# A change to a kernel

A Trainium2 kernel in raw Bass. Each change is traced through the code before it is run; then its result is given, and at the end why.

## The inputs

From the reference program:

~~~python
D_MODEL = 1024
BATCH = 1
SEQ = 256
DEPTH = 2
DEC_BATCH = 8
DEC_SEQ = 1
PAST_LEN = 2048
PAGE_SIZE = 128
D_MIX = D_MODEL
C_CONV = 3 * D_MIX // 8
C_POOL = D_MIX // 4
C_ATT = D_MIX - C_CONV - C_POOL
HEAD_DIM = 64
N_HEADS = C_ATT // HEAD_DIM
CONV_W = 31
POOL_WINDOWS = (2, 4, 8, 16)
N_POOL_GROUPS = 4
POOL_GC = C_POOL // N_POOL_GROUPS
POOL_BUF = 15
DILATIONS = (1, 4, 16)
KEYS_PER_PATTERN = 128
N_PAT = 3
SEG = KEYS_PER_PATTERN + 1
MAX_WINDOW = 2048
ROPE_THETA = 10000.0
EPS = 1e-6
Q_BLOCK = 64
D_IN = 3 * C_CONV + 2 * C_POOL + 4 * C_ATT
kernel_name = "hymba_conv_pool_dilated_decoder_step"
_drawn_inputs = setup_inputs
def setup_inputs(seed: int = 0) -> dict:
    key = jax.random.key(seed)
    ks = jax.random.split(key, 20)
    f32 = jnp.float32
    win_buf = min(MAX_WINDOW, PAST_LEN)
    n = lambda i, shape, s: s * jax.random.normal(ks[i], shape, f32)
    return {
        "x_prompt": n(0, (BATCH, SEQ, D_MODEL), 1.0),
        "x_sample": n(1, (DEC_BATCH, DEC_SEQ, D_MODEL), 1.0),
        "state_conv": n(2, (DEPTH, DEC_BATCH, CONV_W - 1, C_CONV), 0.5),
        "state_pool": n(3, (DEPTH, DEC_BATCH, POOL_BUF, C_POOL), 0.6),
        "cache_k_win": n(4, (DEPTH, DEC_BATCH, win_buf, N_HEADS, HEAD_DIM), 1.0),
        "cache_v_win": n(5, (DEPTH, DEC_BATCH, win_buf, N_HEADS, HEAD_DIM), 0.6),
        "norm_g": 1.0 + n(6, (DEPTH, D_MODEL), 0.05),
        "w_in": n(7, (DEPTH, D_MODEL, D_IN), D_MODEL ** -0.5),
        "conv_w": n(8, (DEPTH, CONV_W, C_CONV), CONV_W ** -0.5),
        "conv_b": n(9, (DEPTH, C_CONV), 0.02),
        "ln_g": 1.0 + n(10, (DEPTH, C_CONV), 0.05),
        "ln_b": n(11, (DEPTH, C_CONV), 0.02),
        "pool_w": n(12, (DEPTH, N_POOL_GROUPS, POOL_GC, POOL_GC), POOL_GC ** -0.5),
        "pool_scale": 1.0 + n(13, (DEPTH, C_POOL), 0.1),
        "q_norm_g": 1.0 + n(14, (DEPTH, HEAD_DIM), 0.05),
        "k_norm_g": 1.0 + n(15, (DEPTH, HEAD_DIM), 0.05),
        "w_out": n(16, (DEPTH, D_MIX, D_MODEL), 0.5 * D_MIX ** -0.5),
    }
def setup_inputs(seed=0):
    import zlib
    import numpy as np
    out = dict(_drawn_inputs(seed))
    spreads = {}
    factors = {'conv_b': 8.0, 'ln_g': 6.088, 'ln_b': 8.0, 'pool_scale': 3.163, 'q_norm_g': 21.592}
    for name, (base, spread) in spreads.items():
        noise = np.random.default_rng([zlib.crc32(name.encode()), seed]).standard_normal(out[name].shape)
        drawn = base * np.exp(spread * noise) if base else spread * noise
        out[name] = __import__('jax').numpy.asarray(drawn.astype(out[name].dtype))
    for name, factor in factors.items():
        out[name] = (out[name] * factor).astype(out[name].dtype)
    return out
~~~

## The kernel

This version passes the check below. Parts that the changes do not touch are left out, as marked.

~~~python
from contextlib import ExitStack
import numpy as np
import concourse.bass as bass
from concourse import mybir
F32 = mybir.dt.float32
ALU = mybir.AluOpType
ACT = mybir.ActivationFunctionType
AX = mybir.AxisListType
P = 128
DEPTH, D_MODEL, SEQ, NS, PAST = 2, 1024, 256, 8, 2048
C_CONV, C_POOL, C_ATT, HD = 384, 256, 384, 64
NH = C_ATT // HD
CONV_W, POOL_BUF, POOL_WINDOWS = 31, 15, (2, 4, 8, 16)
DILATIONS, KEYS = (1, 4, 16), 128
EPS = 1e-6
D_IN = 3 * C_CONV + 2 * C_POOL + 4 * C_ATT
T = SEQ + NS
KD = D_MODEL // P
CT, PT_, AT = C_CONV // P, C_POOL // P, C_ATT // P
TAIL = CONV_W - 1
PER_S = P // NS
PAIRS = NS // 2
SAMPLE_ORDER = [s + PAIRS * e for s in range(PAIRS) for e in range(2)]
SCALE = float(HD) ** -0.5
MASKED = -1e30
GATHER = []
# ... lines 27 to 31 left out
SLOTS = sum(g[2] for g in GATHER)
NEW = SLOTS
SCORE_CUTS = [(a, a + 4) for a in range(0, SLOTS, 4)]
COL = {}
_c = 0
for _n, _w in (("a_val", C_CONV), ("a_glu", C_CONV), ("a_gate", C_CONV), ("b_val", C_POOL), ("b_gate", C_POOL),
               ("q", C_ATT), ("k", C_ATT), ("v", C_ATT), ("c_gate", C_ATT)):
    COL[_n] = _c
    _c += _w
ROW_CW = 0
ROW_PS = CONV_W * CT
HALVED = ROW_PS + PT_
ROW_CB = HALVED
ROW_LG = ROW_CB + CT
ROW_LB = ROW_LG + CT
ROW_NG = ROW_LB + CT
ROW_QN = ROW_NG + KD
ROW_KN = ROW_QN + 1
ROWS = ROW_KN + 1
PROJ = []
for _t in range(CT):
    PROJ += [("a_val", _t, "w0", _t * P), ("a_glu", _t, "w0", C_CONV + _t * P)]
PROJ += [("a_gate", t, "w0", 2 * C_CONV + t * P) for t in range(CT)]
PROJ += [("q", t, "w1", t * P) for t in range(AT)]
PROJ += [("k", t, "w1", C_ATT + t * P) for t in range(AT)]
PROJ += [("v", t, "w1", 2 * C_ATT + t * P) for t in range(AT)]
PROJ += [("c_gate", t, "w0", 2 * C_CONV + t * P) for t in range(AT)]
PROJ += [("b_val", t, "w2", t * P) for t in range(PT_)]
PROJ += [("b_gate", t, "w2", C_POOL + t * P) for t in range(PT_)]
NPROJ = len(PROJ)
PIDX = {(g, t): n for n, (g, t, _, _) in enumerate(PROJ)}
GATES = [(g, t) for g, t, _, _ in PROJ if g in ("a_glu", "a_gate", "c_gate", "b_gate")]
GATE_USED = {"a_glu": "u_ok", "c_gate": "sig_c_ok", "a_gate": "sig_a_ok", "b_gate": "sig_b_ok"}
NGATES = len(GATES)
TANH_SET, LOG_SET = "exp_and_others", "natural_log_exp_and_others"
RING = 3
NRING = NPROJ + KD
assert NRING % RING == 0
CONV_TAPS = CONV_W * CT
# ... lines 71 to 73 left out
SV_CUTS = [(0, 8), (8, 16), (16, SLOTS + 1)]
_behind = {
# ... lines 76 to 83 left out
    21: [("probT", 4), ("score", 5), ("out", 3), ("ktok", 1), ("pnorm", 5)],
    22: [("probT", 5), "ln1", ("out", 4), ("out", 5), ("spv", 0), "pool"],
    23: ["ln2", "pool_ps", ("spv", 1), "ln3"],
    24: [("spv", 2), ("poolw", 0), ("poolw", 1), "spT"],
}
def taps_of(counts, done):
    left, out = list(counts), []
    while sum(left):
        t = max(range(CT), key=lambda i: (left[i] > 0, not (out and out[-1][1] == i), left[i]))
        out.append((done[t], t))
        done[t] += 1
        left[t] -= 1
    return out
SCHEDULE = ["par", "rms"]
TAPS = []
# ... lines 99 to 112 left out
TR = {}
# ... lines 114 to 117 left out
NTR = len(TR)
ST = {}
# ... lines 120 to 122 left out
NST = len(ST)
NRT = 2 * AT + PT_
TABLE_BEFORE = {("proj", 0): TANH_SET, ("norm", 0): LOG_SET, ("proj", PIDX[("c_gate", 0)]): TANH_SET,
                "ln2": LOG_SET, ("proj", PIDX[("b_gate", 0)]): TANH_SET, ("wout", 0): LOG_SET}
assert set(TABLE_BEFORE) <= set(SCHEDULE)
ACT_SCHEDULE = [_s for _s in SCHEDULE if _s != "ln2"]
ACT_SCHEDULE.insert(ACT_SCHEDULE.index(("proj", PIDX[("b_gate", 0)])), "ln2")
PIECE_ROWS = 3
HALF_ROWS = 1008
FAR_LO, FAR_STEP = GATHER[1][0], GATHER[1][1]
EVEN_ROWS = (FAR_LO - 1) // (16 * PIECE_ROWS) * 16 * PIECE_ROWS
ODD_PIECES = (FAR_LO - 1 - EVEN_ROWS) // PIECE_ROWS * PIECE_ROWS
COPIES = [("k", s, a, a + HALF_ROWS) for s in range(NS) for a in (0, HALF_ROWS)]
COPIES += [("v", s, a, b) for s in range(NS) for a, b in ((0, 768), (768, EVEN_ROWS), (FAR_LO, GATHER[0][0]))]
IN_FLIGHT = 16
assert DEPTH * len(COPIES) % IN_FLIGHT == 0
XROUNDS = 5
def sample_rows(s):
    first = 2 * PER_S * (s // 2) + s % 2
    return slice(first, first + 2 * PER_S - 1, 2)
def multiplicity(off):
    return sum((off >= 0) & (off % d == 0) & (off <= d * KEYS) for d in DILATIONS)
def constants():
# ... lines 146 to 148 left out
    pos = np.concatenate([np.arange(SEQ), np.full(NS, PAST)]).astype(f)
    ang = (pos[None, :] * inv[:, None]).astype(f)
    part = np.arange(P)
    cos, sin = np.cos(ang)[part % half].astype(f), np.sin(ang)[part % half].astype(f)
    ident = np.eye(P, dtype=f)
    heads = (part[:, None] // HD == part[None, :] // HD).astype(f)
    rot = np.zeros((P, P), f)
    for m in range(P):
        rot[m + half if m % HD < half else m - half, m] = -1.0 if m % HD < half else 1.0
    def log_of(c):
        return np.where(c > 0, np.log(np.maximum(c, 1)), MASKED).astype(f)
    i, j = part[:, None], np.arange(SEQ)[None, :]
    bias = np.concatenate([log_of(multiplicity(i - j[:, :P])), log_of(multiplicity(P + i - j))], axis=1)
    sample, a = 2 * (part // (2 * PER_S)) + part % 2, part[:, None] % (2 * PER_S) // 2
    offs = [PAST - (lo + d * (n * a + np.arange(n)[None, :])) for lo, d, n in GATHER]
    sbias = np.concatenate([log_of(multiplicity(o)) for o in offs]
                           + [log_of(np.where(a == 0, multiplicity(np.zeros_like(a)), 0))], axis=1)
    mask = (sample[:, None] == np.arange(NS)[None, :]).astype(f)
    win = np.array(POOL_WINDOWS)[np.stack([part // 64, 2 + part // 64], axis=1)]
    first = np.minimum(np.arange(POOL_BUF + 1)[None, None, :] + 1, win[:, :, None])
    inv_cnt = (f(1.0) / first.astype(f)).astype(f).reshape(P, -1)
    inv_win = (f(1.0) / win.astype(f)).astype(f)
    eps = np.full((P, 1), EPS, f)
    parts = dict(ident=ident, eps=eps, heads=heads, rot=rot, cos=cos, sin=sin, bias=bias,
                 sbias=sbias, mask=mask, inv_cnt=inv_cnt, inv_win=inv_win)
    at, n = {}, 0
# ... lines 175 to 178 left out
def trunk_program(nc, ins, const, const_at, outs):
    (y_prompt, y_sample, o_conv_p, o_pool_p, o_k_p, o_v_p, o_conv_s, o_pool_s, o_k_s, o_v_s) = outs
    with ExitStack() as ctx:
        def sb(name, shape):
            return ctx.enter_context(nc.sbuf_tensor(name, shape, F32))
        def bank(name):
            return ctx.enter_context(nc.psum_tensor(name, [P, 512], F32))
        def sem(name):
            return ctx.enter_context(nc.semaphore(name))
        cst = sb("cst", [P, const.shape[1]])
        C = {name: cst[:, a:b] for name, (a, b) in const_at.items()}
        ones = sb("ones", [P, P])
        w0 = sb("w0", [P, KD, 3 * C_CONV])
        w1 = sb("w1", [P, KD, 3 * C_ATT])
        w2 = sb("w2", [P, KD, 2 * C_POOL])
        wbuf = {"w0": w0, "w1": w1, "w2": w2}
        kv = sb("kv", [P, SLOTS, C_ATT])
        x_tok = kv[:, :, :].rearrange("p a b -> p (a b)")
# ... lines 197 to 202 left out
        qk = sb("qk", [P, 2 * AT, T])
        x_sum = sb("x_sum", [P, 3])
        diagonal = qk[:, 0, :]
        r_h = sb("r_h", [P, T])
        sqg = sb("sqg", [P, 4, T])
# ... lines 208 to 258 left out
        S = {}
        for name, n in dict(
                par_in=10 * 16, st_in=2 * 16, pw_in=4 * 16, q_in=16, v_w_in=16, b_in=16, c_in=16,
                a_val_in=16, a_gate_in=16, wo_in=16, k_in=3 * NS * 16, v_in=3 * NS * 16,
                v_near_out=NS * 16, v_far_out=NS * 16, v_out=16, k_out=16, new_out=4 * 16, tail_out=4 * 16, state_out=2 * 16,
                pj_full=NRING, pj_free0=NRING // RING, pj_free1=NRING // RING, pj_free2=NRING // RING,
# ... lines 265 to 273 left out
            per[name] = n
        early_in, const_in, x_in = sem("early_in"), sem("const_in"), sem("x_in")
        squared, diagonal_ok = sem("squared"), sem("diagonal_ok")
        bulk_out, y_out = sem("bulk_out"), sem("y_out")
        copy_out = [sem(f"copy_out{i}") for i in range(IN_FLIGHT)]
        zeroed, x_turned, x_copied = sem("zeroed"), sem("x_turned"), sem("x_copied")
        y_turned, y_copied, y_half_copied = sem("y_turned"), sem("y_copied"), sem("y_half_copied")
        dve_done = sem("dve_done")
        block = ctx.enter_context(nc.Block())
        START = ("pj_free0", "pj_free1", "pj_free2", "tr_free", "rt_free", "sc_free", "o_free")
        first = {name: 1 for name in START}
        def nth(l, name, n):
            return l * per[name] + n + first.get(name, 0)
        cache = {"k": ins["cache_k_win"], "v": ins["cache_v_win"]}
        @block.sync
        def _(sp):
            def one(name, l):
                return ins[name][bass.ds(l, 1)]
            def gather(kind, l, name, used=None):
                at = 0
                for lo, d, n in GATHER:
                    if used is not None:
                        last = next(i for i, (a, b) in enumerate(SCORE_CUTS) if b >= at + n)
                        sp.wait_ge(S[used], nth(l, used, last + 1))
                    for s in SAMPLE_ORDER:
                        rows = one(f"cache_{kind}_win", l)[:, s, lo:lo + d * n * PER_S]
                        rows = rows.rearrange("o (a b e) h d -> (o a) b e (h d)", a=PER_S, e=d)[:, :, 0, :]
                        sp.dma_start(kv[sample_rows(s), at:at + n, :], rows).then_inc(S[name], 16)
                    at += n
            def put_back_values(l):
                out = o_v_s[bass.ds(l, 1)]
                at = 0
                for (lo, d, n), name in zip(GATHER, ("v_near_out", "v_far_out")):
                    for s in SAMPLE_ORDER:
                        rows = out[:, s, lo - 1:lo - 1 + d * n * PER_S]
                        rows = rows.rearrange("o (a b e) h d -> (o a) b e (h d)", a=PER_S, e=d)[:, :, 0, :]
                        sp.dma_start(rows, kv[sample_rows(s), at:at + n, :]).then_inc(S[name], 16)
                    at += n
            def weights(l, buf, at, w_name, c0, n, name):
                sp.dma_start(buf[:, :, at:at + n],
                             one(w_name, l)[:, :, c0:c0 + n].rearrange("o (k p) n -> p (o k) n", p=P))\
                    .then_inc(S[name], 16)
            def params(l):
                sp.wait_ge(S["tr_full"], nth(l - 1, "tr_full", TR["par"] + 1))
                for r0, name, pat in ((ROW_CW, "conv_w", "o w (t c) -> (o w t) c"), (ROW_CB, "conv_b", "o (t c) -> (o t) c"),
                                      (ROW_LG, "ln_g", "o (t c) -> (o t) c"), (ROW_LB, "ln_b", "o (t c) -> (o t) c"),
                                      (ROW_PS, "pool_scale", "o (t c) -> (o t) c"), (ROW_NG, "norm_g", "o (t c) -> (o t) c")):
                    src = one(name, l).rearrange(pat, c=P)
                    sp.dma_start(prow[r0:r0 + src.shape[0], :], src).then_inc(S["par_in"], 16)
                for r0, name in ((ROW_QN, "q_norm_g"), (ROW_KN, "k_norm_g")):
                    for h in range(2):
                        sp.dma_start(prow[r0:r0 + 1, h * HD:(h + 1) * HD], one(name, l)).then_inc(S["par_in"], 16)
            def states(l):
                sp.wait_ge(S["tr_full"], nth(l - 1, "tr_full", TR["st1"] + 1))
                sp.dma_start(st_conv[:, :, :], one("state_conv", l).rearrange("o (r s) w c -> (o s w) r c", r=2)
                             ).then_inc(S["st_in"], 16)
                sp.dma_start(st_pool[:, :], one("state_pool", l).rearrange("o s w c -> (o s w) c")).then_inc(S["st_in"], 16)
            early = const_at["eps"][1]
            sp.dma_start(x_tok[:, 0:2 * D_MODEL].rearrange("p (r d) -> p r d", r=2),
                         ins["x_prompt"].rearrange("b (r p) d -> p (b r) d", p=P)).then_inc(x_in, 16)
            sp.dma_start(x_tok[0:NS, 2 * D_MODEL:3 * D_MODEL],
                         ins["x_sample"].rearrange("s t d -> (s t) d")).then_inc(x_in, 16)
            sp.dma_start(cst[:, 0:early], const[:, 0:early]).then_inc(early_in, 16)
            weights(0, w0, 0, "w_in", COL["a_val"], 2 * C_CONV, "a_val_in")
            sp.dma_start(cst[:, early:], const[:, early:]).then_inc(const_in, 16)
            for l in range(DEPTH):
                if l == 0:
                    weights(l, w0, 2 * C_CONV, "w_in", COL["a_gate"], C_CONV, "a_gate_in")
                sp.wait_ge(zeroed, 1)
                if l > 0:
                    sp.wait_ge(S["rt_full"], nth(l, "rt_full", 0))
                for g in range(len(POOL_WINDOWS)):
                    r = 64 * (g % 2)
                    sp.dma_start(pw[r:r + 64, g // 2, r:r + 64], one("pool_w", l)[:, g].rearrange("o c d -> (o c) d"))\
                        .then_inc(S["pw_in"], 16)
                sp.wait_ge(x_copied, XROUNDS)
                if l > 0:
                    sp.wait_ge(S["sc_full"], nth(l - 1, "sc_full", NH + 1))
                    for name in ("v_near_out", "v_far_out"):
                        sp.wait_ge(S[name], nth(l - 1, name, per[name]))
                gather("k", l, "k_in")
                if l > 0:
                    sp.wait_ge(S["pj_full"], nth(l - 1, "pj_full", NPROJ))
                weights(l, w2, 0, "w_in", COL["b_val"], 2 * C_POOL, "b_in")
                gather("v", l, "v_in", "ks_used")
                if l < DEPTH - 1:
                    sp.wait_ge(S["pj_full"], nth(l, "pj_full", PIDX[("a_glu", CT - 1)] + 1))
                    weights(l + 1, w0, 0, "w_in", COL["a_val"], 2 * C_CONV, "a_val_in")
                for name, out, keep in (("state_conv", o_conv_s, TAIL - 1), ("state_pool", o_pool_s, POOL_BUF - 1)):
                    sp.dma_start(out[bass.ds(l, 1), :, 0:keep].rearrange("o s w c -> (o s) (w c)").rearrange("s (e x) -> e s x", e=16),
                                 one(name, l)[:, :, 1:keep + 1].rearrange("o s w c -> (o s) (w c)").rearrange("s (e x) -> e s x", e=16))\
                        .then_inc(S["state_out"], 16)
                if l < DEPTH - 1:
                    sp.wait_ge(S["pj_full"], nth(l, "pj_full", PIDX[("c_gate", AT - 1)] + 1))
                    weights(l + 1, w0, 2 * C_CONV, "w_in", COL["a_gate"], C_CONV, "a_gate_in")
                    params(l + 1)
                    states(l + 1)
                sp.wait_ge(S["v_in"], nth(l, "v_in", per["v_in"]))
                put_back_values(l)
            y_rows = y_prompt.rearrange("b (r p) d -> r p (b d)", p=P)
            sp.wait_ge(y_copied, 1)
            sp.dma_start(y_rows[0][:, 0:512], x_tok[:, 0:512]).then_inc(y_out, 16)
            sp.wait_ge(y_copied, 2)
            sp.dma_start(y_rows[1][:, 0:512], x_tok[:, D_MODEL:D_MODEL + 512]).then_inc(y_out, 16)
            sp.wait_ge(y_copied, 4)
            sp.dma_start(y_rows[0][:, 512:], x_tok[:, 512:D_MODEL]).then_inc(y_out, 16)
            sp.wait_ge(y_half_copied, 1)
            sp.dma_start(y_rows[1][:, 512:], x_tok[:, D_MODEL + 512:2 * D_MODEL]).then_inc(y_out, 16)
            sp.wait_ge(y_copied, 5)
            sp.dma_start(y_sample.rearrange("s t d -> (s t) d"), x_tok[0:NS, 2 * D_MODEL:3 * D_MODEL]).then_inc(y_out, 16)
            sp.wait_ge(bulk_out, 16 * 3)
            for i in range(IN_FLIGHT):
                sp.wait_ge(copy_out[i], 16 * DEPTH * len(COPIES) // IN_FLIGHT)
            for name in ("v_near_out", "v_far_out", "v_out", "k_out", "new_out", "tail_out", "state_out"):
                sp.wait_ge(S[name], DEPTH * per[name])
            sp.wait_ge(y_out, 80)
        @block.gpsimd
        def _(pool):
            for name in START:
                pool.sem_inc(S[name], 1)
            pool.wait_ge(x_in, 32)
            for l in reversed(range(DEPTH)):
                for i, (kind, s, a, b) in enumerate(COPIES):
                    n = (DEPTH - 1 - l) * len(COPIES) + i
                    cache, out = (ins["cache_k_win"], o_k_s) if kind == "k" else (ins["cache_v_win"], o_v_s)
                    if a < FAR_LO or kind == "k":
                        dst = out[l, s, a:b].rearrange("(c e r) h d -> c e (r h d)", c=16, r=PIECE_ROWS)
                        src = cache[l, s, a + 1:b + 1].rearrange("(c e r) h d -> c e (r h d)", c=16, r=PIECE_ROWS)
                    else:
                        dst = out[l, s, a:b].rearrange("(c e f) h d -> c e (f h d)", c=16, f=FAR_STEP)[:, :, 0:PIECE_ROWS * C_ATT]
                        src = cache[l, s, a:b].rearrange("(c e f) h d -> c e (f h d)", c=16, f=FAR_STEP)[:, :, C_ATT:FAR_STEP * C_ATT]
                    pool.dma_start(dst, src, max_dma_last_dim=PIECE_ROWS * C_ATT * 4).then_inc(copy_out[n % IN_FLIGHT], 16)
            cache, out = (t.rearrange("l s t h d -> (l s) (t h d)") for t in (ins["cache_k_win"], o_k_s))
            pool.dma_start(out[:, 2 * HALF_ROWS * C_ATT:(PAST - 1) * C_ATT],
                           cache[:, (2 * HALF_ROWS + 1) * C_ATT:]).then_inc(bulk_out, 16)
            cache, out = (t.rearrange("l s t h d -> (l s) (t h d)") for t in (ins["cache_v_win"], o_v_s))
            for a, b in ((EVEN_ROWS, EVEN_ROWS + ODD_PIECES), (EVEN_ROWS + ODD_PIECES, FAR_LO - 1)):
                pool.dma_start(out[:, a * C_ATT:b * C_ATT], cache[:, (a + 1) * C_ATT:(b + 1) * C_ATT],
                               max_dma_last_dim=PIECE_ROWS * C_ATT * 4).then_inc(bulk_out, 16)
        @block.tensor
        def _(pe):
            def turn(out, in_, rows):
                return nc.tensor.transpose(out, in_, C["ident"][0:rows, 0:rows])
            pe.wait_ge(early_in, 16)
            pe.wait_ge(x_in, 32)
            for u in range(XROUNDS):
                if u >= 2:
                    pe.wait_ge(x_copied, u - 1)
                out = (psc, po)[u % 2]
                if u < 4:
                    r, k0 = u // 2, 4 * (u % 2)
                    for k in range(4):
                        col = r * D_MODEL + (k0 + k) * P
                        last = turn(out[:, k * P:(k + 1) * P], x_tok[:, col:col + P], P)
                else:
# ... lines 429 to 432 left out
            def turn_y(k):
                pe.wait_ge(S["xT_ok"], nth(DEPTH - 1, "xT_ok", k + 1))
                half, c = k // 4, slice(k % 4 * P, k % 4 * P + P)
                turn(y_banks[half][0][:, c], xT[:, k, 0:P], P)
                turn(y_banks[half][1][:, c], xT[:, k, P:SEQ], P)
                if k == 4:
                    pe.wait_ge(y_copied, 3)
                last = turn(ptr[0:NS, c], xT[:, k, SEQ:T], P)
                if k % 4 == 3:
                    last.then_inc(y_turned, 1)
            def sum_squares(k):
                return nc.tensor.matmul(ps[:, 0:T], ones[:, :], hT[:, k, :], start=(k == 0), stop=(k == KD - 1))
            pe.wait_ge(diagonal_ok, 1)
            nc.tensor.matmul(ps[:, 0:P], ones[:, :], diagonal[:, 0:P], start=True, stop=True)
            nc.tensor.matmul(ps[:, P:SEQ], ones[:, :], diagonal[:, P:SEQ], start=True, stop=True)
            nc.tensor.matmul(ps[:, SEQ:T], ones[0:NS, :], diagonal[0:NS, SEQ:T], start=True, stop=True).then_inc(S["st_full"], 1)
            for l in range(DEPTH):
                def tr_use(step):
                    pe.wait_ge(S["tr_free"], nth(l, "tr_free", TR[step]))
                for step in SCHEDULE:
# ... lines 453 to 472 left out
                    elif kind == "proj":
                        n = step[1]
                        group, t, buf, col = PROJ[n]
                        if t == 0:
# ... lines 477 to 482 left out
                            elif group in ("q", "c_gate", "b_val"):
                                loaded = {"q": "q_in", "c_gate": "c_in", "b_val": "b_in"}[group]
                                pe.wait_ge(S[loaded], nth(l, loaded, 16))
                        pe.wait_ge(S[f"pj_free{n % RING}"], nth(l, f"pj_free{n % RING}", n // RING))
# ... lines 487 to 604 left out
                    elif kind == "wout":
# ... lines 606 to 610 left out
                        for k in range(KD):
# ... lines 612 to 616 left out
                            if m == 0 and k == CT:
                                pe.wait_ge(S["mix_b"], nth(l, "mix_b", PT_))
                            last = nc.tensor.matmul(pj[n % RING][:, 0:T], w1[:, k, m * P:(m + 1) * P], mix[:, k, :],
                                                    start=(k == 0), stop=(k == KD - 1))
                        last.then_inc(S["pj_full"], 1)
# ... lines 622 to 629 left out
                            if m >= 1:
                                pe.wait_ge(S["xsq"], nth(l, "xsq", m))
                                sum_squares(m - 1)
                            if m == KD - 1:
                                pe.wait_ge(S["xsq"], nth(l, "xsq", KD))
                                sum_squares(m).then_inc(S["st_full"], 1)
        @block.scalar
        def _(act):
            A = nc.scalar.activation
            nc.scalar.preload_act_table_set(LOG_SET)
            for r0, name, pat in ((ROW_CW, "conv_w", "o w (t c) -> (o w t) c"), (ROW_CB, "conv_b", "o (t c) -> (o t) c"),
                                  (ROW_LG, "ln_g", "o (t c) -> (o t) c"), (ROW_LB, "ln_b", "o (t c) -> (o t) c"),
                                  (ROW_PS, "pool_scale", "o (t c) -> (o t) c"), (ROW_NG, "norm_g", "o (t c) -> (o t) c")):
                src = ins[name][bass.ds(0, 1)].rearrange(pat, c=P)
                act.dma_start(prow[r0:r0 + src.shape[0], :], src).then_inc(S["par_in"], 16)
            for r0, name in ((ROW_QN, "q_norm_g"), (ROW_KN, "k_norm_g")):
                for h in range(2):
                    act.dma_start(prow[r0:r0 + 1, h * HD:(h + 1) * HD], ins[name][bass.ds(0, 1)]).then_inc(S["par_in"], 16)
            act.wait_ge(x_in, 32)
            act.wait_ge(early_in, 16)
            unused = hT[:, :, :].rearrange("p k c -> p (k c)")
            for r in range(2):
                A(unused[:, r * D_MODEL:(r + 1) * D_MODEL], x_tok[:, r * D_MODEL:(r + 1) * D_MODEL], ACT.Square,
                  accum_out=x_sum[:, r:r + 1])
            A(mix[0:NS, :, :].rearrange("p k c -> p (k c)")[:, 0:D_MODEL], x_tok[0:NS, 2 * D_MODEL:3 * D_MODEL], ACT.Square,
              accum_out=x_sum[0:NS, 2:3]).then_inc(squared, 1)
            act.wait_ge(squared, 1)
            def weights(l, buf, at, w_name, c0, n, name):
                act.dma_start(buf[:, :, at:at + n],
                              ins[w_name][bass.ds(l, 1)][:, :, c0:c0 + n].rearrange("o (k p) n -> p (o k) n", p=P))\
                    .then_inc(S[name], 16)
            act.dma_start(st_conv[:, :, :], ins["state_conv"][bass.ds(0, 1)].rearrange("o (r s) w c -> (o s w) r c", r=2)
                          ).then_inc(S["st_in"], 16)
            act.dma_start(st_pool[:, :], ins["state_pool"][bass.ds(0, 1)].rearrange("o s w c -> (o s w) c")).then_inc(S["st_in"], 16)
            act.wait_ge(S["a_val_in"], 16)
            weights(0, w1, 0, "w_in", COL["q"], 3 * C_ATT, "q_in")
            for l in range(DEPTH):
                def rsqrt_of(dst, src, scale, free_n, ok_sem, n):
                    A(dst, src, ACT.Ln, scale=scale, bias=C["eps"]).then_inc(S["st_free"], 1)
                    act.wait_ge(S["st_free"], nth(l, "st_free", free_n))
                    A(dst, dst, ACT.Exp, scale=-0.5).then_inc(S[ok_sem], 1)
                    act.wait_ge(S[ok_sem], nth(l, ok_sem, n))
                for step in ACT_SCHEDULE:
                    kind = step[0] if isinstance(step, tuple) else step
                    if step in TABLE_BEFORE:
                        nc.scalar.preload_act_table_set(TABLE_BEFORE[step])
                    if kind == "st0":
                        act.wait_ge(S["tr_full"], nth(l, "tr_full", TR[step] + 1))
                        A(u_smp[:, 0:2, :, 0:TAIL], ptr[:, 0:480].rearrange("p (t s w) -> p t s w", t=2, s=NS), ACT.Copy,
                          scale=2.0).then_inc(S["tr_free"], 1)
                        act.wait_ge(S["tr_free"], nth(l, "tr_free", TR[step] + 1))
                    elif kind == "st1":
                        act.wait_ge(S["tr_full"], nth(l, "tr_full", TR[step] + 1))
                        A(u_smp[:, 2, :, 0:TAIL], ptr[:, 0:240].rearrange("p (s w) -> p s w", s=NS), ACT.Copy, scale=2.0)
                        nc.scalar.copy(p_smp[:, :, :, 0:POOL_BUF],
                                            ptr[:, 240:480].rearrange("p (t s w) -> p t s w", t=2, s=NS)).then_inc(S["tr_free"], 1)
                        act.wait_ge(S["tr_free"], nth(l, "tr_free", TR[step] + 1))
                    elif kind == "rms":
                        act.wait_ge(S["st_full"], nth(l, "st_full", ST[step] + 1))
                        rsqrt_of(r_h[:, :], ps[:, 0:T], 1.0 / D_MODEL, ST[step] + 1, "r_h_ok", 1)
                    elif kind == "proj":
                        n = step[1]
                        group, t, _, _ = PROJ[n]
                        src = pj[n % RING][:, 0:T]
                        free = S[f"pj_free{n % RING}"]
                        act.wait_ge(S["pj_full"], nth(l, "pj_full", n + 1))
                        if group in "qk":
                            i = n - PIDX[("q", 0)]
                            if i >= 2:
                                act.wait_ge(S["qk_ok"], nth(l, "qk_ok", i - 1))
                            A(sq[:, i % 2, :], src, ACT.Square)
                            gain = par[:, ROW_QN:ROW_QN + 1] if group == "q" else par[:, ROW_KN:ROW_KN + 1]
                            if i == 0:
                                act.wait_ge(S["tr_free"], nth(l, "tr_free", TR["par"] + 1))
                            A(qg[:, i % 2, :], src, ACT.Copy, scale=gain).then_inc(S["qk_raw"], 1)
                            act.wait_ge(S["qk_raw"], nth(l, "qk_raw", i + 1))
                            act.sem_inc(free, 1)
                        elif group == "v":
                            nc.scalar.copy(vT[:, t, :], src).then_inc(S["v_raw"], 1)
                            act.wait_ge(S["v_raw"], nth(l, "v_raw", t + 1))
                            act.sem_inc(free, 1)
                            if t == AT - 1:
                                weights(l, w1, 0, "w_out", 0, D_MODEL, "wo_in")
                        elif (group, t) in GATES:
                            e = GATES.index((group, t))
                            if e >= 2:
                                g2, t2 = GATES[e - 2]
                                act.wait_ge(S[GATE_USED[g2]], nth(l, GATE_USED[g2], t2 + 1))
                            A(ex[:, e % 2, :], src, ACT.Tanh, scale=0.5).then_inc(S["sig_ok"], 1)
                            act.wait_ge(S["sig_ok"], nth(l, "sig_ok", e + 1))
                            if group == "a_glu":
                                act.sem_inc(free, 1)
                            if (group, t) == ("a_gate", CT - 1):
                                weights(l, w0, 2 * C_CONV, "w_in", COL["c_gate"], C_ATT, "c_in")
                        elif group == "b_val":
                            nc.scalar.copy(p_ext[:, t, POOL_BUF:], src[:, 0:SEQ])
# ... lines 726 to 743 left out
                    elif kind in ("rep_q", "rep_k", "rep_v"):
# ... lines 745 to 754 left out
                        for t in range(AT):
                            last = nc.scalar.copy(rep[:, t, :].rearrange("p (q a r) -> p q a r", q=PAIRS, r=2),
                                                  src[:, t, SEQ:T].rearrange("p (q r) -> p q r", r=2)[:, :, None, :]
                                                  .to_broadcast([P, PAIRS, PER_S, 2]))
                        last.then_inc(S["rep_ok"], 1)
# ... lines 760 to 790 left out
                    elif kind in ("conv_p", "conv_s", "pool_ps"):
                        if kind == "conv_p" and l > 0:
                            act.wait_ge(S["tail_out"], l * per["tail_out"])
                        copies = {"conv_p": ((t_conv_p, ptr[0:TAIL, 0:C_CONV], o_conv_p, None),),
                                  "conv_s": ((t_conv_s, ptr[0:NS, 0:C_CONV], o_conv_s, TAIL - 1),),
                                  "pool_ps": ((t_pool_p, ptr[0:POOL_BUF, 0:C_POOL], o_pool_p, None),
                                              (t_pool_s, ptr[0:NS, C_POOL:2 * C_POOL], o_pool_s, POOL_BUF - 1))}[kind]
                        act.wait_ge(S["tr_full"], nth(l, "tr_full", TR[step] + 1))
# ... lines 799 to 802 left out
                        for dst, _, out, row in copies:
                            o = out[bass.ds(l, 1)].rearrange("l b w c -> (l b w) c") if row is None else \
                                out[bass.ds(l, 1), :, row].rearrange("l s c -> (l s) c")
                            act.dma_start(o, dst[:, :]).then_inc(S["tail_out"], 16)
# ... lines 807 to 815 left out
                        A(lns, yc[:, :, :], ACT.Tanh, scale=0.5).then_inc(S["ztanh"], 1)
                        act.wait_ge(S["ztanh"], nth(l, "ztanh", 1))
                    elif kind == "wout":
                        m = step[1]
                        if l == DEPTH - 1:
                            continue
                        act.wait_ge(S["xT_ok"], nth(l, "xT_ok", m + 1))
                        A(hT[:, m, :], xT[:, m, :], ACT.Square).then_inc(S["xsq"], 1)
                        if l + 1 < DEPTH and m == 5:
                            act.wait_ge(S["pj_full"], nth(l, "pj_full", NPROJ + 6))
                            weights(l + 1, w1, 0, "w_in", COL["q"], 2 * C_ATT, "q_in")
                        if l + 1 < DEPTH and m == KD - 1:
                            act.wait_ge(S["pj_full"], nth(l, "pj_full", NRING))
                            weights(l + 1, w1, 2 * C_ATT, "w_in", COL["v"], C_ATT, "v_w_in")
                        if m == KD - 1:
                            act.wait_ge(S["xsq"], nth(l, "xsq", KD))
            for name in ("v_near_out", "v_far_out"):
                act.wait_ge(S[name], DEPTH * per[name])
            act.wait_ge(y_turned, 1)
            for r in range(2):
                nc.scalar.copy(x_tok[:, r * D_MODEL:r * D_MODEL + 512], y_banks[0][r][:, :]).then_inc(y_copied, 1)
            nc.scalar.copy(x_tok[0:NS, 2 * D_MODEL:2 * D_MODEL + 512], ptr[0:NS, :]).then_inc(y_copied, 1)
            act.wait_ge(y_turned, 2)
            nc.scalar.copy(x_tok[:, 512:D_MODEL], y_banks[1][0][:, :]).then_inc(y_copied, 1)
            nc.scalar.copy(x_tok[0:NS, 2 * D_MODEL + 512:3 * D_MODEL], ptr[0:NS, :]).then_inc(y_copied, 1)
        @block.vector
        def _(dve):
            V = nc.vector
            V.memset(ones[:, :], 1.0)
            V.memset(u_ext[:, :, 0:TAIL], 0.0)
            V.memset(p_ext[:, :, 0:POOL_BUF], 0.0)
            V.memset(mx[:, :, :], 0.0)
            V.memset(pw[:, :, :], 0.0).then_inc(zeroed, 1)
            dve.wait_ge(zeroed, 1)
            dve.wait_ge(early_in, 16)
            dve.wait_ge(squared, 1)
            for r in range(2):
                V.tensor_scalar(diagonal[:, r * P:(r + 1) * P], C["ident"], x_sum[:, r:r + 1], None, ALU.mult)
            V.tensor_scalar(diagonal[0:NS, SEQ:T], C["ident"][0:NS, 0:NS], x_sum[0:NS, 2:3], None, ALU.mult).then_inc(diagonal_ok, 1)
            dve.wait_ge(diagonal_ok, 1)
            for u in range(XROUNDS):
                dve.wait_ge(x_turned, u + 1)
                src = (psc, po)[u % 2]
                if u < 4:
                    r, k0 = u // 2, 4 * (u % 2)
                    V.tensor_copy(xT[:, k0:k0 + 4, r * P:(r + 1) * P], src[:, :].rearrange("p (k c) -> p k c", k=4))\
                        .then_inc(x_copied, 1)
                else:
                    V.tensor_copy(xT[:, :, SEQ:T], src[:, 0:KD * NS].rearrange("p (k c) -> p k c", k=KD)).then_inc(x_copied, 1)
            dve.wait_ge(x_copied, XROUNDS)
            for l in range(DEPTH):
                chain = [0]
                def link(ins):
                    chain[0] += 1
                    ins.then_inc(dve_done, 1)
                    dve.wait_ge(dve_done, l * DVE_LINKS + chain[0])
                def sigmoid(group, t):
                    e = GATES.index((group, t))
                    dve.wait_ge(S["sig_ok"], nth(l, "sig_ok", e + 1))
                    return ex[:, e % 2, :]
                for step in SCHEDULE:
                    kind = step[0] if isinstance(step, tuple) else step
                    if kind == "par":
                        dve.wait_ge(S["tr_full"], nth(l, "tr_full", TR[step] + 1))
                        V.tensor_scalar(par[:, 0:HALVED], ptr[:, 0:HALVED], 0.5, None, ALU.mult)
                        V.tensor_copy(par[:, HALVED:], ptr[:, HALVED:ROWS]).then_inc(S["tr_free"], 1)
                        dve.wait_ge(S["tr_free"], nth(l, "tr_free", TR[step] + 1))
                    elif kind == "rms":
                        dve.wait_ge(S["r_h_ok"], nth(l, "r_h_ok", 1))
                        for k in range(KD):
                            V.scalar_tensor_tensor(out=hT[:, k, :], in0=xT[:, k, :], scalar=par[:, ROW_NG + k:ROW_NG + k + 1],
                                                   in1=r_h[:, :], op0=ALU.mult, op1=ALU.mult).then_inc(S["h_ok"], 1)
                        dve.wait_ge(S["h_ok"], nth(l, "h_ok", KD))
                    elif kind == "norm":
                        i = step[1]
                        if l == 0 and i == 0:
                            dve.wait_ge(const_in, 16)
                        dve.wait_ge(S["qk_raw"], nth(l, "qk_raw", i + 1))
                        V.tensor_tensor(roped[:, :], qg[:, i % 2, :], C["cos"], ALU.mult)
                        dve.wait_ge(S["rt_full"], nth(l, "rt_full", i + 1))
                        V.tensor_tensor(ropes[:, :], prt[:, 0:T], C["sin"], ALU.mult).then_inc(S["rt_free"], 1)
                        dve.wait_ge(S["rt_free"], nth(l, "rt_free", i + 1))
                        link(V.tensor_tensor(roped[:, :], roped[:, :], ropes[:, :], ALU.add))
                        dve.wait_ge(S["qk_r"], nth(l, "qk_r", i + 1))
                        V.tensor_tensor(qk[:, i, :], roped[:, :], r_qk[:, i % 2, :], ALU.mult).then_inc(S["qk_ok"], 1)
# ... lines 901 to 937 left out
                    elif kind == "pnorm":
                        h = step[1]
                        dve.wait_ge(S["p_raw"], nth(l, "p_raw", h + 1))
                        link(V.reciprocal(rl[:, h % 2, :], lsum[:, h % 2, :]))
                        V.tensor_scalar(sc[:, h % 2, 0:P], sc[:, h % 2, 0:P], rl[:, h % 2, 0:1], None, ALU.mult)
                        V.tensor_scalar(sc[:, h % 2, P:3 * P], sc[:, h % 2, P:3 * P], rl[:, h % 2, 1:2], None, ALU.mult).then_inc(S["p_ok"], 1)
                        dve.wait_ge(S["p_ok"], nth(l, "p_ok", h + 1))
                    elif kind == "out":
# ... lines 946 to 954 left out
                    elif kind == "sscore":
                        i = step[1]
                        a, b = SCORE_CUTS[i]
                        if i == 0:
                            dve.wait_ge(S["k_in"], nth(l, "k_in", per["k_in"]))
                            dve.wait_ge(S["tr_free"], nth(l, "tr_free", TR["qb"] + 1))
                        V.tensor_tensor(kv[:, a:b, :], kv[:, a:b, :], qb[:, None, :].to_broadcast([P, b - a, C_ATT]),
                                        ALU.mult).then_inc(S["kprod_ok"], 1)
                        dve.wait_ge(S["kprod_ok"], nth(l, "kprod_ok", i + 1))
# ... lines 964 to 970 left out
                    elif kind == "ssoft0":
                        link(V.scalar_tensor_tensor(out=ssc[:, :, :], in0=ssc[:, :, :], scalar=SCALE,
                                                    in1=C["sbias"][:, :, None].to_broadcast([P, SLOTS + 1, NH]),
                                                    op0=ALU.mult, op1=ALU.add))
                        link(V.tensor_reduce(mx[:, 0, 0:NH], ssc[:, :, :].rearrange("p j h -> p h j"), AX.X, ALU.max))
                        link(V.transpose(mx[:, 1, :], mx[:, 0, :]))
                        link(V.tensor_reduce(mx2[:, :], mx[:, 1, :].rearrange("p (a g) -> p g a", g=2), AX.X, ALU.max))
                        link(V.tensor_copy(mx[:, 2, :].rearrange("p (a g) -> p a g", g=2), mx2[:, None, :].to_broadcast([P, PER_S, 2])))
                        link(V.transpose(mx[:, 3, :], mx[:, 2, :]))
                        V.tensor_tensor(ssc[:, :, :], ssc[:, :, :], mx[:, 3, None, 0:NH].to_broadcast([P, SLOTS + 1, NH]),
                                             ALU.subtract).then_inc(S["ssub"], 1)
                        dve.wait_ge(S["ssub"], nth(l, "ssub", 1))
                    elif kind == "ssoft1":
                        dve.wait_ge(S["sexp"], nth(l, "sexp", 1))
                        link(V.tensor_tensor(spm[:, :, :],
                                             spr[:, :, :].rearrange("p j h -> p (j h)")[:, :, None].to_broadcast([P, (SLOTS + 1) * NH, NS]),
                                             C["mask"][:, None, :].to_broadcast([P, (SLOTS + 1) * NH, NS]), ALU.mult))
                        V.tensor_reduce(spsum[:, :], spm[:, :, :].rearrange("p (j h) s -> p (h s) j", h=NH), AX.X, ALU.add).then_inc(S["spm_ok"], 1)
                        dve.wait_ge(S["spm_ok"], nth(l, "spm_ok", 1))
                    elif step == ("spv", len(SV_CUTS) - 1):
                        dve.wait_ge(S["sc_full"], nth(l, "sc_full", NH + 1))
                        rows = NH * NS
                        link(V.reciprocal(srl[:, :], psc[0:rows, C_ATT:C_ATT + 1]))
                        V.tensor_scalar(so[0:rows, :], psc[0:rows, 0:C_ATT], srl[:, :], None, ALU.mult).then_inc(S["so_ok"], 1)
                        dve.wait_ge(S["so_ok"], nth(l, "so_ok", 1))
                        dve.sem_inc(S["sc_free"], 1)
# ... lines 997 to 1020 left out
                    elif kind == "sconv":
                        for t in range(CT):
                            link(V.tensor_tensor(uw[:, :, :], u_smp[:, t, :, :], cw[:, t, None, :].to_broadcast([P, NS, CONV_W]), ALU.mult))
                            link(V.tensor_reduce(yc[:, t, SEQ:T], uw[:, :, :], AX.X, ALU.add))
                            link(V.tensor_scalar_add(yc[:, t, SEQ:T], yc[:, t, SEQ:T], par[:, ROW_CB + t:ROW_CB + t + 1]))
                    elif kind == "pool":
                        dve.wait_ge(S["b_val_ok"], nth(l, "b_val_ok", PT_))
                        L = POOL_BUF + SEQ
# ... lines 1029 to 1058 left out
                    elif kind == "ln1":
                        dve.wait_ge(S["st_full"], nth(l, "st_full", ST[step] + 1))
                        V.scalar_tensor_tensor(out=yc[:, :, :], in0=ps[:, None, 0:T].to_broadcast([P, CT, T]), scalar=-1.0 / C_CONV,
                                               in1=yc[:, :, :], op0=ALU.mult, op1=ALU.add).then_inc(S["yc_ok"], 1)
                        dve.wait_ge(S["yc_ok"], nth(l, "yc_ok", 1))
                        dve.sem_inc(S["st_free"], 1)
                    elif kind == "ln2":
                        dve.wait_ge(S["rstd_ok"], nth(l, "rstd_ok", 1))
                        link(V.tensor_tensor(yc[:, :, :], yc[:, :, :], r_h[:, None, :].to_broadcast([P, CT, T]), ALU.mult))
                        for t in range(CT):
                            last = V.tensor_scalar(yc[:, t, :], yc[:, t, :], par[:, ROW_LG + t:ROW_LG + t + 1],
# ... lines 1070 to 1091 left out
DVE_LINKS = 40
_INS = ["x_prompt", "x_sample", "state_conv", "state_pool", "cache_k_win", "cache_v_win", "norm_g", "w_in", "conv_w",
        "conv_b", "ln_g", "ln_b", "pool_w", "pool_scale", "q_norm_g", "k_norm_g", "w_out"]
_OUTS = [(1, SEQ, D_MODEL), (NS, 1, D_MODEL), (DEPTH, 1, TAIL, C_CONV), (DEPTH, 1, POOL_BUF, C_POOL),
         (DEPTH, 1, SEQ, NH, HD), (DEPTH, 1, SEQ, NH, HD), (DEPTH, NS, TAIL, C_CONV), (DEPTH, NS, POOL_BUF, C_POOL),
         (DEPTH, NS, PAST, NH, HD), (DEPTH, NS, PAST, NH, HD)]
def kernel(**inputs):
# ... lines 1099 to 1102 left out
    for name in _INS:
        a = np.ascontiguousarray(inputs[name])
        arrays[f"in_{name}"] = a
        ins[name] = nc.dram_tensor(f"in_{name}", a.shape, F32, kind="ExternalInput").ap()
    at, table = constants()
    arrays["in_const"] = table
    const = nc.dram_tensor("in_const", table.shape, F32, kind="ExternalInput").ap()
    outs = [nc.dram_tensor(f"out_{i}", s, F32, kind="ExternalOutput").ap() for i, s in enumerate(_OUTS)]
# ... lines 1111 to 1114 left out
~~~

## The check

Each version is built for the chip and then run in the instruction-level simulator with its race detector on. The run must end, and the outputs must be finite and agree with the reference within bounds. A version can fail by a data race, a semaphore race, a deadlock, NaN or inf, wrong values, a read of memory that it has not written, or a refusal by the build. The simulator fills memory that was never written with NaN and refuses most reads of bytes that still belong to an earlier tile.

## Change 1, to the kernel above

~~~diff
--- before.py
+++ after.py
@@ -347,6 +347,7 @@
                     sp.dma_start(pw[r:r + 64, g // 2, r:r + 64], one("pool_w", l)[:, g].rearrange("o c d -> (o c) d"))\
                         .then_inc(S["pw_in"], 16)
                 sp.wait_ge(x_copied, XROUNDS)
+                sp.wait_ge(squared, 1)
                 if l > 0:
                     sp.wait_ge(S["sc_full"], nth(l - 1, "sc_full", NH + 1))
                     for name in ("v_near_out", "v_far_out"):
@@ -391,7 +392,7 @@
         def _(pool):
             for name in START:
                 pool.sem_inc(S[name], 1)
-            pool.wait_ge(x_in, 32)
+            pool.wait_ge(x_copied, 1)
             for l in reversed(range(DEPTH)):
                 for i, (kind, s, a, b) in enumerate(COPIES):
                     n = (DEPTH - 1 - l) * len(COPIES) + i
@@ -661,8 +662,6 @@
             act.dma_start(st_conv[:, :, :], ins["state_conv"][bass.ds(0, 1)].rearrange("o (r s) w c -> (o s w) r c", r=2)
                           ).then_inc(S["st_in"], 16)
             act.dma_start(st_pool[:, :], ins["state_pool"][bass.ds(0, 1)].rearrange("o s w c -> (o s w) c")).then_inc(S["st_in"], 16)
-            act.wait_ge(S["a_val_in"], 16)
-            weights(0, w1, 0, "w_in", COL["q"], 3 * C_ATT, "q_in")
             for l in range(DEPTH):
                 def rsqrt_of(dst, src, scale, free_n, ok_sem, n):
                     A(dst, src, ACT.Ln, scale=scale, bias=C["eps"]).then_inc(S["st_free"], 1)
@@ -687,6 +686,9 @@
                     elif kind == "rms":
                         act.wait_ge(S["st_full"], nth(l, "st_full", ST[step] + 1))
                         rsqrt_of(r_h[:, :], ps[:, 0:T], 1.0 / D_MODEL, ST[step] + 1, "r_h_ok", 1)
+                        if l == 0:
+                            act.wait_ge(S["a_val_in"], 16)
+                            weights(0, w1, 0, "w_in", COL["q"], 3 * C_ATT, "q_in")
                     elif kind == "proj":
                         n = step[1]
                         group, t, _, _ = PROJ[n]
@@ -847,12 +849,6 @@
             V.memset(mx[:, :, :], 0.0)
             V.memset(pw[:, :, :], 0.0).then_inc(zeroed, 1)
             dve.wait_ge(zeroed, 1)
-            dve.wait_ge(early_in, 16)
-            dve.wait_ge(squared, 1)
-            for r in range(2):
-                V.tensor_scalar(diagonal[:, r * P:(r + 1) * P], C["ident"], x_sum[:, r:r + 1], None, ALU.mult)
-            V.tensor_scalar(diagonal[0:NS, SEQ:T], C["ident"][0:NS, 0:NS], x_sum[0:NS, 2:3], None, ALU.mult).then_inc(diagonal_ok, 1)
-            dve.wait_ge(diagonal_ok, 1)
             for u in range(XROUNDS):
                 dve.wait_ge(x_turned, u + 1)
                 src = (psc, po)[u % 2]
@@ -863,6 +859,12 @@
                 else:
                     V.tensor_copy(xT[:, :, SEQ:T], src[:, 0:KD * NS].rearrange("p (k c) -> p k c", k=KD)).then_inc(x_copied, 1)
             dve.wait_ge(x_copied, XROUNDS)
+            dve.wait_ge(early_in, 16)
+            dve.wait_ge(squared, 1)
+            for r in range(2):
+                V.tensor_scalar(diagonal[:, r * P:(r + 1) * P], C["ident"], x_sum[:, r:r + 1], None, ALU.mult)
+            V.tensor_scalar(diagonal[0:NS, SEQ:T], C["ident"][0:NS, 0:NS], x_sum[0:NS, 2:3], None, ALU.mult).then_inc(diagonal_ok, 1)
+            dve.wait_ge(diagonal_ok, 1)
             for l in range(DEPTH):
                 chain = [0]
                 def link(ins):
~~~

### Trace

1. The diff in order.
- SP: `sp.wait_ge(squared, 1)` is added after the `x_copied` wait and before `gather("k", ...)`, in both layers. It concerns `kv`/`x_tok`.
- Pool: the wait before the DRAM copies changes from `x_in` 32 to `x_copied` 1.
- ACT, before the loop: the `a_val_in` wait and the load of `w1` from `w_in` (sem `q_in`) are removed.
- ACT, step "rms": both are added behind `rsqrt_of`, under `l == 0`.
- DVE: the block with waits `early_in` and `squared`, three writes of `diagonal`, and `diagonal_ok` moves from before the XROUNDS loop to after it.

2. Who still guards `x_tok`, which is `kv`? Readers are PE (transposes) and ACT (three Squares). Before, DVE waited for `squared` ahead of its first `x_copied` increment, so SP's `x_copied` 5 covered the Squares too. Now DVE can reach `x_copied` 5 with ACT still squaring. Does the k gather overwrite rows under ACT? SP now waits for `squared` 1 itself. The increment sits on the third Square, and the Trainium skill's PSUM page describes ScalarE's queue as strict FIFO, so the earlier two precede it. The PE reads are covered by `x_turned` 5 ahead of the last copy. Both readers are finished before the first gather DMA.

3. `squared` as a semaphore: one increment in the program, by ACT. Waits of 1 stand on ACT, DVE and SP; in layer 1 SP's wait is already met. No other increment can meet it.

4. DVE in the new order. u=0: waits `x_turned` 1, copies `psc` to `xT[:,0:4,0:128]`, `x_copied` 1. u=2: PE needed `x_copied` 1 before reusing `psc`; DVE provides it with no help from ACT. u=4: PE needs `x_copied` 3; DVE copies the sample columns, reaching 5. Does any of these copies need the removed waits? They read PSUM and write `xT`; PE itself waits for `early_in` before using the identity. ACT writes `hT`, `mix` and `x_sum` in that period, none of which DVE touches there.

5. Could PE and DVE wait on each other? PE waits for `diagonal_ok` only after all five rounds of transposes. DVE reaches the block after `x_copied` 5, which needs exactly those five. ACT's Squares wait only for `x_in` 32 and `early_in` 16, from DMAs that SP issues without a wait. The chain ends.

6. Operands of the moved block. `C["ident"]` lies in the early part of `cst`, and `early_in` 16 is still waited for. `x_sum[:,0:2]` and `x_sum[0:NS,2:3]` are covered by `squared`. `diagonal` is `qk[:,0,:]`; its next printed writer is "norm" 0, behind `qk_r`, `rt_full` and the projections, far after PE's three matmuls put into `ps`. The matmuls also read `ones`; its memset precedes `zeroed`, which DVE waits for before `diagonal_ok`. Columns 0:128, 128:256 and 256:264 are written, the last only on partitions 0:8, and the third matmul reads only those 8.

7. `hT` and `mix`: ACT's Squares write them as scratch. DVE's first `hT` write waits for `r_h_ok`, behind `st_full`, behind `diagonal_ok`, behind `squared`. `mix` writers in left-out lines follow in layer steps, which DVE enters only after `squared`.

8. PSUM `psc` and `po`: does PE's later use meet DVE's last copies? PE's layer work now follows `diagonal_ok`, which comes after `x_copied` 5 on DVE. That order is stronger than before.

9. The `w1` load. ACT at layer 0 "rms" waits for `st_full`, runs Ln and Exp, increments `r_h_ok`, and then waits for `a_val_in` 16, a DMA SP issued before any wait. DVE's `h_ok` needs only `r_h_ok`, already given. PE reads `w1` first at q, behind `q_in` 16. "rms" comes second in `SCHEDULE`, ahead of every q projection, so no cycle forms. `weights` is defined before the loop. Layer 1's `q_in` increment comes from "wout" m=5, giving 32; the guard stops a second one. `w1` has no earlier user.

10. Pool: `x_copied` is incremented by DVE alone, so threshold 1 is the first copy. The START increments stand ahead of this wait, so nobody starves. The copies go DRAM to DRAM and touch neither `x_tok` nor `xT`; their rows, `copy_out[n % 16]` counts and final waits are unchanged. A later start changes no order that SP relies on, since `put_back_values` writes other rows.

11. No new buffer or operand shape appears. The riskiest new access is the k gather over `x_tok` while ACT may be squaring, closed by `sp.wait_ge(squared, 1)`. The forecast is that the version passes.

Verdict before the run: it passes the check (chance of passing: 96 in 100).

### Result

The version passed the check. It also gave the right result on a Trainium2 chip.

## Why change 1 passed

A near version failed with a data race:

~~~text
RaceCondition: Single-core race (core 0)
WRITE(kv) without proper synchronization with prior op READ(kv) which is Activation instruction #13, but this WRITE is only synchronized with Activation instructions through #0. The current op is SDMA packets on HWDGE queue of SP (qSPDynamicHW) engines 0,1,2,3,4,5,6,7,8,9,10,11,12,13,14,15 (#10 on engine 0).
Prior Instruction I-1532 : ACT Activation out=[dt.float32@mix_set:[[2112, 8], [1, 1024]], dt.float32@x_sum_set+2:[[3, 8], [1, 1]]] in=[dt.float32@kv_set+2048:[[7680, 8], [1, 1024]], 0, 1, 0] func=ActivationFunctionType.Square  update:S[squared]++1
[cut]
~~~

From that version to this one:

~~~diff
--- before.py
+++ after.py
@@ -348,4 +348,5 @@
                         .then_inc(S["pw_in"], 16)
                 sp.wait_ge(x_copied, XROUNDS)
+                sp.wait_ge(squared, 1)
                 if l > 0:
                     sp.wait_ge(S["sc_full"], nth(l - 1, "sc_full", NH + 1))
~~~

The change could most easily have broken the reuse of `kv`. `x_tok` is a view of `kv`. ACT's three Squares read it, PE's transposes read it, and SP's `gather("k", l, "k_in")` then overwrites it by DMA.

In the kernel before the change, DVE executed `dve.wait_ge(squared, 1)` ahead of its first `x_copied` increment. SP's `sp.wait_ge(x_copied, XROUNDS)` therefore covered the Squares as well as the transposes. With that DVE block moved behind the copies, `x_copied` 5 says nothing about ACT. The added `sp.wait_ge(squared, 1)` restores the order directly: its increment sits on the third Square.

The near version differs by this line alone. Its message names a WRITE of `kv` on SP's HWDGE queue against the read in I-1532, a Square from `kv_set+2048` on 8 partitions with accumulator output `x_sum_set+2` and `update:S[squared]++1`. That is the third Square, and the write is likely the first k gather. The message says that the write is ordered with Activation instructions only through #0, while the Square is #13.

The rule comes from the code and the message: a DMA that overwrites part of a buffer must be ordered behind every engine's last read of those bytes, here by a wait.

The trace in hindsight. Step 2 decided it: it asked who still guards `x_tok` and found the lost cover and the new wait. Several rest partly on left-out lines: the `x_turned` increments in step 2, the writers of `mix` in step 7, the full `SCHEDULE` behind "comes second" in step 9, and the rows of `GATHER` behind "writes other rows" in step 10. The simulator pass settles these doubts for the simulator, and the right result on the chip agrees. The order of the first two Squares rests on strict FIFO from the skill page; the message names only the third.

To carry over. When a wait is moved later on one engine, list the other queues that relied on that engine's later increments to cover it, and check that each is still ordered behind the reads that the wait covered, for example by a wait for the original semaphore, or for an increment that still comes behind the moved wait, before it overwrites the shared buffer.
